# A change to a kernel

A Trainium2 kernel in Tile for eight cores. Each change is traced through the code before it is run; then its result is given, and at the end why.

## The inputs

From the reference program:

~~~python
D_MODEL = 1024
BATCH = 1
SEQ = 512
DEPTH = 2
GRID_W = 64
CTX_LEN = 256
N_MIXERS = 2
N_POOL_GROUPS = 4
POOL_WINDOWS = (2, 4, 8, 16)
POOL_GROUP_DIM = D_MODEL // N_POOL_GROUPS
HEAD_DIM = 128
N_Q_HEADS = D_MODEL // HEAD_DIM
N_KV_HEADS = 2
Q_PER_KV = N_Q_HEADS // N_KV_HEADS
QKV_DIM = (N_Q_HEADS + 2 * N_KV_HEADS) * HEAD_DIM
ROPE_THETA = 10000.0
Q_BLOCK = 128
D_FF = 4 * D_MODEL
N_MOD = 6
EPS = 1e-6
N_POOL_LAYERS = (DEPTH + 1) // 2
N_ATTN_LAYERS = DEPTH // 2
kernel_name = 'hybrid_pool_attn_dit_block'
_drawn_inputs = setup_float32
def setup_float32(seed: int = 0) -> dict:
    key = jax.random.key(0)
    ks = jax.random.split(key, 20)
    f32 = jnp.float32
    nrm = lambda k, shape: jax.random.normal(k, shape, f32)
    gain = lambda k, shape: 1.0 + 0.05 * nrm(k, shape)
    return {
        'x': nrm(ks[0], (BATCH, SEQ, D_MODEL)),
        'c': nrm(ks[1], (BATCH, D_MODEL)),
        'ctx': nrm(ks[2], (BATCH, CTX_LEN, D_MODEL)),
        'c_ctx': nrm(ks[3], (D_MODEL,)),
        'w_ada': nrm(ks[4], (DEPTH, D_MODEL, N_MOD * D_MODEL)) * (0.5 * D_MODEL ** -0.5),
        'b_ada': 0.01 * nrm(ks[5], (DEPTH, N_MOD * D_MODEL)),
        'g_mix_pre': gain(ks[6], (DEPTH, D_MODEL)),
        'g_mix_post': gain(ks[7], (DEPTH, D_MODEL)),
        'g_mlp_pre': gain(ks[8], (DEPTH, D_MODEL)),
        'g_mlp_post': gain(ks[9], (DEPTH, D_MODEL)),
        'w_pool': nrm(ks[10], (N_POOL_LAYERS, N_POOL_GROUPS, POOL_GROUP_DIM, POOL_GROUP_DIM)) * POOL_GROUP_DIM ** -0.5,
        'pool_scale': 1.0 + 0.1 * nrm(ks[11], (N_POOL_LAYERS, D_MODEL)),
        'w_qkv': nrm(ks[12], (N_ATTN_LAYERS, D_MODEL, QKV_DIM)) * D_MODEL ** -0.5,
        'g_q': gain(ks[13], (N_ATTN_LAYERS, HEAD_DIM)),
        'g_k': gain(ks[14], (N_ATTN_LAYERS, HEAD_DIM)),
        'w_o': nrm(ks[15], (N_ATTN_LAYERS, D_MODEL, D_MODEL)) * D_MODEL ** -0.5,
        'w_mlp_in': nrm(ks[16], (DEPTH, D_MODEL, D_FF)) * D_MODEL ** -0.5,
        'w_mlp_out': nrm(ks[17], (DEPTH, D_FF, D_MODEL)) * D_FF ** -0.5,
    }
def setup_float32(seed=0):
    import zlib
    import numpy as np
    out = dict(_drawn_inputs(seed))
    spreads = {}
    factors = {'g_mix_pre': 3.306, 'g_mix_post': 2.891, 'g_mlp_post': 2.846, 'g_q': 8.0, 'g_k': 8.0}
    for name, (base, spread) in spreads.items():
        noise = np.random.default_rng([zlib.crc32(name.encode()), seed]).standard_normal(out[name].shape)
        drawn = base * np.exp(spread * noise) if base else spread * noise
        out[name] = __import__('jax').numpy.asarray(drawn.astype(out[name].dtype))
    for name, factor in factors.items():
        out[name] = (out[name] * factor).astype(out[name].dtype)
    return out
def setup_inputs():
    return {k: jnp.asarray(v).astype(jnp.bfloat16) for k, v in setup_float32(0).items()}
~~~

## The kernel

This version passes the check below. Parts that the changes do not touch are left out, as marked.

~~~python
import numpy as np
import concourse.bass as bass
from concourse import mybir
N = 8
SLOTS = 15
BULK = 3
GRID_W = 64
WINDOWS = (2, 4, 8, 16)
def input_shard_spec():
    return {"w_ada": (None, None, ("core_a", "core_b", "hbm"))}
def _window_starts(p):
    return min(max(64 * p - 8, 0), 432), min(max(32 * p - 8, 0), 208)
def _pool_tables():
    t = np.zeros((N, 128, 480), np.float32)
    for p in range(N):
        for (start, rows, base, L, own, n, col) in (
            (_window_starts(p)[0], 80, 0, 512, 64 * p, 64, 0),
            (_window_starts(p)[1], 48, 80, 256, 32 * p, 32, 64),
        ):
            for i in range(n):
                tok = own + i
                for g, w in enumerate(WINDOWS):
# ... lines 23 to 28 left out
def _rope_tables():
    t = np.zeros((N, 128, 128), np.float32)
    inv = (10000.0 ** (-np.arange(0, 64, 2, dtype=np.float64) / 64))
    for p in range(N):
        tok = 64 * p + np.arange(64)
        row, col = tok // GRID_W, tok % GRID_W
        for d in range(128):
            ang = (row if d < 64 else col) * inv[d % 32]
            t[p, d, :64] = np.cos(ang)
            t[p, d, 64:] = np.sin(ang)
    return t
def _rotation():
    t = np.zeros((128, 128), np.float16)
    for d in range(128):
        if d % 64 < 32:
            t[d + 32, d] = -1.0
        else:
            t[d - 32, d] = 1.0
    return t
class _Order:
    def __init__(self, idle):
        self.now, self.at, self.tasks, self.idle = 0.0, {}, [], idle
    def add(self, prio, gen, ready=0.0):
        self.tasks.append([prio, gen, ready])
    def later(self, delay, fn):
        def once():
            fn()
            return
            yield
        self.tasks.append([-1, once(), self.now + delay])
    def event(self, key, delay):
        self.at[key] = self.now + delay
    def run(self):
        while self.tasks:
            when = lambda t: t[2] if isinstance(t[2], float) else self.at.get(t[2], 1e9)
            ready = [t for t in self.tasks if when(t) <= self.now]
            if ready:
                t = min(ready, key=lambda t: t[0])
            else:
                t = min(self.tasks, key=lambda t: (when(t), t[0]))
                assert when(t) < 1e9, [t[2] for t in self.tasks]
                self.idle(when(t) - self.now)
                self.now = when(t)
            try:
                got = next(t[1])
                t[2] = got if isinstance(got, tuple) else self.now + float(got)
            except StopIteration:
                self.tasks.remove(t)
def kernel(tc, ins, outs):
    nc = tc.nc
    bf, f16, f32 = mybir.dt.bfloat16, mybir.dt.float16, mybir.dt.float32
    A, Op, X = mybir.ActivationFunctionType, mybir.AluOpType, mybir.AxisListType.X
    out = outs[0]
    SCALE = 128.0 ** -0.5
# ... lines 83 to 91 left out
    ):
        def ps(tag, shape, dt=f32):
            return psum.tile(shape, dt, name=tag, tag=tag, bufs={"big": 3, "mid": 2, "acc": 2, "sml": 1}[tag])
        def wk(tag, shape, dt, bufs):
            return work.tile(shape, dt, name=tag, tag=tag, bufs=bufs)
        def idle(gap):
            count = int((gap - 0.2) / 0.09)
            if count > 0:
                t = ps("sml", [128, 128])
                for _ in range(count):
                    nc.tensor.matmul(t[:], lhsT=ones[:], rhs=neg[:], start=True, stop=True)
        order = _Order(idle)
        def mm(o, lhsT, rhs, start, stop):
            cols = 1
            for d in rhs.shape[1:]:
                cols *= d
            order.now += max(0.026, cols * 0.000513)
            nc.tensor.matmul(o, lhsT=lhsT, rhs=rhs, start=start, stop=stop)
        nc.scalar.preload_act_table_set("natural_log_exp_and_others")
        pid_sp = nc.sync.partition_id()
# ... lines 112 to 115 left out
        cv = one.tile([16, 128], bf, name="cv")
        nc.sync.dma_start(out=cv[0:8, :], in_=ins["c"][0].rearrange("(a b) -> a b", b=128))
        nc.scalar.dma_start(out=cv[8:16, :], in_=ins["c_ctx"][:].rearrange("(a b) -> a b", b=128))
        idb = one.tile([128, 128], bf, name="idb")
# ... lines 120 to 122 left out
        def load(dst, src, limit=True):
            d = nc.sync.dma_start(out=dst, in_=src)
            if limit and len(bulk) >= BULK:
                tc.add_manual_dep(d.ins, bulk[-BULK].ins.name, mybir.DependencyInfo(mybir.DependencyClass.Sync, mybir.DependencyReason.DATA), reason="queue depth")
            bulk.append(d)
        def slot(shape):
            return wts.tile(shape, bf, name="slot", tag="slot", bufs=SLOTS)
        def rows(src, parts, width):
            per = 2048 // width
            ts = []
            for k in range(0, parts, per):
                t = slot([128, per, width])
                for h in range(0, per, per // 2):
                    load(t[:, h : h + per // 2], src(k + h, per // 2).rearrange("(k p) f -> p k f", p=128))
                ts.append(t)
            return lambda k: ts[k // per][:, k % per]
        def load_ada(i, limit):
            ts = []
            for k in (0, 2, 4, 6):
                t = wts.tile([128, 2, 768], bf, name="ada", tag="ada", bufs=4)
                load(t[:], ins["w_ada"][i, k * 128 : (k + 2) * 128, :].rearrange("(k p) f -> p k f", p=128), limit)
                ts.append(t)
            return ts
        ada0 = load_ada(0, False)
        xs = one.tile([128, 1024], bf, name="xs")
# ... lines 148 to 150 left out
        v1 = one.tile([96, 128], bf, name="v1")
        nc.scalar.dma_start(out=v1[:], in_=ins["b_ada"][:, :].rearrange("l (a b) -> (l a) b", b=128))
        ptab = one.tile([128, 5, 96], f16, name="ptab")
        nc.scalar.dma_start(out=ptab[:], in_=pool_tab[bass.ds(pid_act, 1), :, :].rearrange("o p (g t) -> (o p) g t", g=5))
        v2 = one.tile([74, 128], bf, name="v2")
# ... lines 156 to 160 left out
        rope = one.tile([128, 2, 64], f32, name="rope")
        nc.scalar.dma_start(out=rope[:], in_=rope_tab[bass.ds(pid_act, 1), :, :].rearrange("o p (a f) -> (o p) a f", a=2))
        rot = one.tile([128, 128], f16, name="rot")
# ... lines 164 to 168 left out
        def load_in(i):
            win[i] = rows(lambda k, m: ins["w_mlp_in"][i, k * 128 : (k + m) * 128, bass.ds(pid_sp * 512, 512)], 8, 512)
        def load_out(i):
            wout[i] = rows(lambda k, m: ins["w_mlp_out"][i, bass.ds(pid_sp * 512 + k * 128, m * 128), :], 4, 1024)
        load_in(0)
        ada1 = load_ada(1, True)
        held = len(bulk)
# ... lines 176 to 181 left out
        ones = one.tile([128, 128], bf, name="ones")
        nc.vector.memset(ones[:], 1.0)
        neg = one.tile([128, 128], bf, name="neg")
        nc.vector.memset(neg[:], -1.0)
        eps = one.tile([128, 1], f32, name="eps")
        nc.vector.memset(eps[:], 1e-6)
        U3, U2 = (0, 1, 2), (0, 1)
        CH = {0: ((0, 4), (4, 8)), 1: ((0, 8),), 2: ((0, 8),)}
        mods_all = [one.tile([128, 8, 12], f32, name=f"mods_all{i}") for i in range(2)]
        mods_own = [one.tile([128, 12], f32, name=f"mods_own{i}") for i in range(2)]
        h_all = [{u: [one.tile([128, 8, (b - a) * n], f16, name=f"h_all{i}{u}{a}") for a, b in CH[u]] for u in us} for i, us in ((0, U3), (1, U2))]
        p_all = [{u: [one.tile([128, 8, 2 * n], bf, name=f"p_all{i}{u}{j}") for j in range(4)] for u in us} for i, us in ((0, U3), (1, U2))]
        k_all = [one.tile([128, 2, 8, n], f16, name=f"k_all{u}") for u in U3]
        v_all = [one.tile([128, 2, 8, n], bf, name=f"v_all{u}") for u in U3]
        o_all = [one.tile([128, 8, 256], bf, name=f"o_all{u}") for u in U2]
# ... lines 197 to 200 left out
        with tc.collective(replica_groups=[list(range(N))], shared_outs=[t[:] for t in shared], sems=48) as cc:
            sems = iter(cc.sems)
            def gather(dst, src, pattern="R p f -> S p R f"):
                s = next(sems)
                return s, cc.remote_dma_broadcast_einops(dst, src, remote_sem=s, repeat=pattern), dst
            def alltoall(dst, src):
                s = next(sems)
                return s, cc.remote_dma_broadcast_einops(dst, src, remote_sem=s, rearrange="R p S f -> S p R f"), dst
            def arrive(t):
                cc.wait_inc(t[0], t[1], acquire=[t[2]])
            def ada_mods(i, w):
                mp = ps("sml", [128, 6, 2, 2])
                for k in range(8):
                    for j in range(6):
                        mm(mp[:, j], w[k // 2][:, k % 2, j * 128 : (j + 1) * 128], sil[:, k], k == 0 and j == 0, k == 7 and j == 5)
                nc.vector.tensor_reduce(mods_own[i][:], mp[:].rearrange("p j c h -> p (j c) h"), axis=X, op=Op.add)
                return gather(mods_all[i][:], mods_own[i][:])
            with tc.manual_schedule(engines={mybir.EngineType.PE, mybir.EngineType.DVE}):
                cT_ps = ps("mid", [128, 16], bf)
                nc.tensor.transpose(cT_ps[:], cv[:], idb[0:16, 0:16])
                cT = one.tile([128, 16], f32, name="cT")
                nc.vector.tensor_copy(cT[:], cT_ps[:])
                sg = one.tile([128, 16], f32, name="sg")
# ... lines 224 to 227 left out
                sil = one.tile([128, 8, 2, 2], bf, name="sil")
# ... lines 229 to 231 left out
                b_ps = ps("mid", [128, 96], bf)
                nc.tensor.transpose(b_ps[:], v1[:], idb[0:96, 0:96])
                bT = one.tile([128, 2, 48], f32, name="bT")
# ... lines 235 to 238 left out
                g_ps = ps("mid", [128, 74], bf)
                nc.tensor.transpose(g_ps[:], v2[:], idb[0:74, 0:74])
                gT = one.tile([128, 74], f32, name="gT")
                nc.vector.tensor_copy(gT[:], g_ps[:])
                junk = one.tile([128, 1024], bf, name="junk")
                ss = one.tile([128, 1], f32, name="ss")
                sp = one.tile([128, 2], f32, name="sp")
# ... lines 246 to 249 left out
                nc.scalar.activation(ss[:], ss[:], A.Exp, scale=-0.5)
                nc.vector.tensor_scalar(out=ptab[:, 0:4, :], in0=ptab[:, 0:4, :], scalar1=ss[:], scalar2=None, op0=Op.mult)
                idle(2.1)
                pd = []
                for u in U3:
                    t = ps("big", [128, 8, 2, n])
# ... lines 256 to 259 left out
                psq = one.tile([128, 8, 128], bf, name="psq")
                ps2 = one.tile([128, 8], f32, name="ps2")
# ... lines 262 to 264 left out
            def gv(j, i):
                return gT[:, 16 * j + 8 * i : 16 * j + 8 * i + 8].unsqueeze(2).to_broadcast([128, 8, 2])
            def mod_vectors(i):
                arrive(mx_[i])
                mall = mods_all[i][:].rearrange("p r (j c) -> p (r j) c", c=2)
                v = {nm: one.tile([128, 8, 2], f32, name=f"{nm}_{i}") for nm in ("a1", "g1", "a2", "g2")}
                def plus(o, j, k=1):
                    nc.vector.tensor_tensor(o, mall[:, 8 * j : 8 * (j + k)], bT[:, i, 8 * j : 8 * (j + k)].unsqueeze(2).to_broadcast([128, 8 * k, 2]), op=Op.add)
                def times(nm, j):
                    nc.vector.tensor_tensor(v[nm][:], v[nm][:], gv(j, i), op=Op.mult)
                mv[i] = v
                plus(v["a1"][:], 1)
                times("a1", 0)
                yield
                plus(v["g1"][:], 2)
                times("g1", 1)
                if i == 0:
                    nc.vector.tensor_tensor(v["g1"][:], v["g1"][:], gT[:, 64:72].unsqueeze(2).to_broadcast([128, 8, 2]), op=Op.mult)
                plus(v["a2"][:], 4)
                times("a2", 2)
                v["s2"] = one.tile([128, 8, 2], f16, name=f"s2_{i}")
                plus(v["s2"][:], 3)
                plus(v["g2"][:], 5)
                times("g2", 3)
                if i == 1:
                    v["s1"] = one.tile([128, 8, 2], f32, name="s1_1")
                    plus(v["s1"][:], 0)
                    v["S1"] = one.tile([128, 2, 8, n], f16, name="S1")
                    for c in range(2):
                        nc.vector.tensor_copy(v["S1"][:, c], v["s1"][:, :, c].unsqueeze(2).to_broadcast([128, 8, n]))
            def col(v, u):
                return v[:, :, u // 2].unsqueeze(2).to_broadcast([128, 8, n])
            def stats(sq, lhsT=None):
                t = ps("sml", [128, n])
                for c in range(8):
                    mm(t[:], ones[:] if lhsT is None else lhsT[:, c], sq[:, c, :], c == 0, c == 7)
                r = wk("r", [128, n], f32, 3)
                nc.scalar.activation(r[:], t[:], A.Ln, scale=1.0 / 1024, bias=eps[:])
                nc.scalar.activation(r[:], r[:], A.Exp, scale=-0.5)
                return r[:].unsqueeze(1).to_broadcast([128, 8, n])
            def norm(src, g, u, lhsT=None):
                sq = wk("sq", [128, 8, n], bf, 3)
                nc.scalar.activation(sq[:], src, A.Square)
                z = wk("z", [128, 8, n], f32, 4)
                nc.vector.tensor_tensor(z[:], src, col(g, u), op=Op.mult)
                yield 0.65
                r = stats(sq, lhsT)
                return z, r
            def post_norm(u, y, g, xin, xout, lhsT=None):
                z, r = yield from norm(y, g, u, lhsT)
                nc.vector.tensor_tensor(z[:], z[:], r, op=Op.mult)
                nc.vector.tensor_tensor(xout, z[:], xin, op=Op.add)
            x1 = [one.tile([128, 8, n], f32, name=f"x1{u}") for u in U3]
            x2 = [one.tile([128, 8, n], f32, name=f"x2{u}") for u in U3]
            x3 = [one.tile([128, 8, n], f32, name=f"x3{u}") for u in U2]
            hx, px, kx, vx = {}, {}, {}, {}
            def mlp_input(i, u, x):
                z, r = yield from norm(x, mv[i]["a2"], u)
                if i == 0:
                    order.event(("stats", u), 0.0)
                hx[i, u] = []
                for (a, b), dst in zip(CH[u], h_all[i][u]):
                    h = wk(f"h{b - a}", [128, (b - a) * n], f16, 3)
                    nc.vector.tensor_tensor(h[:].rearrange("p (c t) -> p c t", t=n), z[:, a:b], r[:, a:b], op=Op.mult)
                    def send(dst=dst, h=h, b=b):
                        hx[i, u].append(gather(dst[:], h[:]))
                        if b == CH[u][0][1]:
                            order.event(("h", i, u), (2.0 if i == 0 else 1.4) + (0.0 if u == 0 else 0.9))
                        if (i, u, b) == (0, 0, 4):
                            hold.append(cc.last_trigger)
                    order.later(1.0 + 0.025 * b, send)
            hold = []
            def start(u):
                dT = wk("dT", [128, 8, n], f16, 3)
                nc.vector.tensor_tensor(dT[:], pd[u][:, :, 0], col(mv[0]["a1"], u), op=Op.mult)
                yield 0.45
                y = ps("mid" if u else "acc", [128, 8, n])
                for c in range(8):
                    g, e = c // 2, c % 2
                    for k in range(2):
                        mm(y[:, c], wpool[:, g, k, e * 128 : (e + 1) * 128], dT[:, 2 * g + k], k == 0, k == 1)
                yield from post_norm(u, y[:], mv[0]["g1"], pd[u][:, :, 1], x1[u][:], psq)
                yield 1.7
                yield from mlp_input(0, u, x1[u][:])
            bias = [one.tile([128, 4, 2], f32, name=f"bias{i}") for i in range(2)]
            def shift_bias(i):
                t = ps("sml", [128, 4, 2])
                for f in range(4):
                    for k in range(8):
                        mm(t[:, f], win[i](k)[:, f * 128 : (f + 1) * 128], mv[i]["s2"][:, k], k == 0, k == 7)
                nc.vector.tensor_copy(bias[i][:], t[:])
                yield 0.0
            def mlp(i, u):
                yield ("h", i, u)
                banks = [ps("big", [128, k, 8 * n]) for k in (2, 1, 1)]
                up = [banks[0][:, 0], banks[0][:, 1], banks[1][:, 0], banks[2][:, 0]]
                act = wk("act", [128, 4, 8 * n], bf, 2)
                def evac(f):
                    r = wk("relu", [128, 8 * n], f16, 3)
                    nc.scalar.activation(r[:], up[f], A.Relu, bias=bias[i][:, f, u // 2 : u // 2 + 1])
                    nc.vector.tensor_tensor(act[:, f], r[:], r[:], op=Op.mult)
                pieces = list(zip(CH[u], h_all[i][u], hx[i, u]))
                for j, ((a, b), t, x) in enumerate(pieces):
                    arrive(x)
                    hv = t[:].rearrange("p r (c t) -> p r c t", t=n)
                    for f in range(4):
                        for k in range(a, b):
                            mm(up[f].rearrange("p (r t) -> p r t", t=n), win[i](k)[:, f * 128 : (f + 1) * 128], hv[:, :, k - a, :],
                               k == 0 and f != 1, k == 7 and f != 0)
                        if b == 8 and f > 0:
                            for e in (0, 1) if f == 1 else (f,):
                                evac(e)
                        yield 0.0
                px[i, u] = []
                order.event(("up", i, u), 0.0)
                yield 0.0
                for j in range(4):
                    po = wk("po", [128, 8, 2, n], bf, 5)
                    dn = ps("mid", [128, 2, 8 * n])
                    for f in range(4):
                        for c in range(2):
                            mm(dn[:, c], wout[i](f)[:, (2 * j + c) * 128 : (2 * j + c + 1) * 128], act[:, f], f == 0 and c == 0, f == 3 and c == 1)
                    pov, dnv = po[:].rearrange("p r c t -> p c r t"), dn[:].rearrange("p c (r t) -> p c r t", t=n)
                    if j % 2 == 0:
                        nc.scalar.copy(pov, dnv)
                    else:
                        nc.vector.tensor_copy(pov, dnv)
                    def send(j=j, po=po):
                        px[i, u].append(alltoall(p_all[i][u][j][:], po[:].rearrange("p r c t -> p r (c t)")))
                        order.event(("p", i, u, j), 1.9 if i == 0 else 1.3)
                        if j == 3:
                            order.event(("sent", i, u), 0.0)
                    order.later(0.85, send)
                    yield 0.0
            def sum_parts(i, u):
                yield ("p", i, u, 0)
                m = ps("acc", [128, 8, n])
                for j in range(4):
                    yield ("p", i, u, j)
                    arrive(px[i, u][j])
                    for r in range(8):
                        mm(m[:, 2 * j : 2 * j + 2].rearrange("p c t -> p (c t)"), idb[:], p_all[i][u][j][:, r, :], r == 0, r == 7)
                return m
            gcos = one.tile([128, 2, 64], f32, name="gcos")
            rq = one.tile([128, 2, 128], f16, name="rq")
            def head_consts():
                for j in range(2):
                    nc.vector.tensor_scalar(out=rq[:, j], in0=rot[:], scalar1=gT[:, 72 + j : 73 + j], scalar2=None, op0=Op.mult)
                    nc.vector.tensor_scalar(out=gcos[:, j], in0=rope[:, 0], scalar1=gT[:, 72 + j : 73 + j], scalar2=None, op0=Op.mult)
                yield 0.0
            def head_norm(src, heads):
                w = heads * n
                sq = wk("sq", [128, 256], bf, 3)[:, 0:w]
                nc.scalar.activation(sq, src, A.Square)
                yield 0.45 if heads == 2 else 0.65
                t = ps("mid", [128, w])
                mm(t[:], ones[:], sq, True, True)
                r = wk("hr", [128, 256], f32, 2)[:, 0:w]
                nc.scalar.activation(r, t[:], A.Ln, scale=1.0 / 128, bias=eps[:])
                nc.scalar.activation(r, r, A.Exp, scale=-0.5)
                qn = wk("qn", [128, 256], f16, 2)[:, 0:w]
                nc.vector.tensor_tensor(qn, src, r, op=Op.mult)
                return qn
            def rotate(qn, heads, j, u, out_t):
                w = heads * n
                rp = ps("mid", [128, w])
                mm(rp[:], rq[:, j], qn, True, True)
                sl = slice(n * u, n * u + n)
                t1 = wk("t1", [128, 256], f32, 2)[:, 0:w].rearrange("p (h t) -> p h t", t=n)
                nc.vector.tensor_tensor(t1, qn.rearrange("p (h t) -> p h t", t=n), gcos[:, j, sl].unsqueeze(1).to_broadcast([128, heads, n]), op=Op.mult)
                t2 = wk("t2", [128, 256], f32, 2)[:, 0:w].rearrange("p (h t) -> p h t", t=n)
                nc.vector.tensor_tensor(t2, rp[:].rearrange("p (h t) -> p h t", t=n), rope[:, 1, sl].unsqueeze(1).to_broadcast([128, heads, n]), op=Op.mult)
                nc.vector.tensor_tensor(out_t, t1, t2, op=Op.add)
            h1 = [one.tile([128, 8, n], f16, name=f"h1{u}") for u in U3]
            qT = [one.tile([128, 8, n], f16, name=f"qT{u}") for u in U2]
            vt = [one.tile([128, 2, 2, 128], bf, name=f"vt{u}") for u in U3]
            def middle(u):
                m = yield from sum_parts(0, u)
                yield from post_norm(u, m[:], mv[0]["g2"], x1[u][:], x2[u][:])
                yield 1.7
                yield ("mv", 1)
                z, r = yield from norm(x2[u][:], mv[1]["a1"], u)
                hz = wk("hz", [128, 8, n], f16, 2)
                nc.vector.tensor_tensor(hz[:], z[:], r, op=Op.mult)
                nc.vector.tensor_tensor(h1[u][:], hz[:], mv[1]["S1"][:, u // 2], op=Op.add)
                order.event(("h1", u), 1.7)
            def keys_values(u):
                yield ("h1", u)
                kv = ps("big", [128, 4, n])
                for j in (2, 3, 0, 1):
                    for k in range(8):
                        mm(kv[:, j], wkv(k)[:, j * 128 : (j + 1) * 128], h1[u][:, k], k == 0, k == 7)
                vo = wk("vo", [128, 2, n], bf, 2)
                nc.scalar.copy(vo[:], kv[:, 2:4])
                def send_v():
                    vx[u] = gather(v_all[u][:], vo[:], "R p h t -> S p h R t")
                    order.event(("v", u), 2.2)
                order.later(0.5, send_v)
                order.event(("kv", u), 0.1)
                kn = yield from head_norm(kv[:, 0:2].rearrange("p h t -> p (h t)"), 2)
                ko = wk("ko", [128, 2, n], f16, 2)
                if u < 2:
                    yield 1.1
                    rotate(kn, 2, 1, u, ko[:])
                else:
                    nc.vector.tensor_scalar(out=ko[:].rearrange("p h t -> p (h t)"), in0=kn, scalar1=gT[:, 73:74], scalar2=None, op0=Op.mult)
                yield 0.7 if u < 2 else 1.2
                kx[u] = gather(k_all[u][:], ko[:], "R p h t -> S p h R t")
                order.event(("k", u), 2.1)
            def queries(u):
                yield ("h1", u)
                q = ps("big", [128, 8, n])
                for j in range(8):
                    for k in range(8):
                        mm(q[:, j], wq(k)[:, j * 128 : (j + 1) * 128], h1[u][:, k], k == 0, k == 7)
                    if j % 2:
                        yield 0.0
                qn = yield from head_norm(q[:].rearrange("p h t -> p (h t)"), 8)
                yield 1.6
                rotate(qn, 8, 0, u, qT[u][:])
                order.event(("q", u), 1.3)
            def values(u):
                yield ("v", u)
                arrive(vx[u])
                t = ps("mid", [128, 2, 2, 128], bf)
                for hk in range(2):
                    for j in range(2):
                        nc.tensor.transpose(t[:, hk, j], v_all[u][:, hk, 4 * j : 4 * j + 4].rearrange("p r t -> p (r t)"), idb[:])
                nc.vector.tensor_copy(vt[u][:], t[:])
            mxs = one.tile([128, 2, 2, 2], f32, name="mxs")
            mq = one.tile([128, 4], f32, name="mq")
            dg = one.tile([128, 4, 128], bf, name="dg")
            def qtile(u, hk):
                return qT[u][:, 4 * hk : 4 * hk + 4].rearrange("p h t -> p (h t)")
            def keys(ku, hk):
                return k_all[ku][:, hk].rearrange("p r t -> p (r t)")
            def maxima():
                yield ("kv", 2)
                yield ("k", 0)
                arrive(kx[0])
                yield ("k", 1)
                arrive(kx[1])
                for u in U2:
                    yield ("q", u)
                    for hk in range(2):
                        s = ps("big", [128, 2, 256])
                        for ku in range(2):
                            mm(s[:, ku], qtile(u, hk), keys(ku, hk), True, True)
                        nc.vector.reduce_max(mxs[:, u, hk, 0:1], s[:].rearrange("p a b -> p (a b)"), axis=X)
                        yield 0.0
                yield ("k", 2)
                arrive(kx[2])
                with tc.manual_schedule(engines={mybir.EngineType.DVE}):
                    for u in U2:
                        s = ps("big", [128, 2, 256])
                        for hk in range(2):
                            mm(s[:, hk], qtile(u, hk), keys(2, hk), True, True)
                        for hk in range(2):
                            t = 2 * u + hk
                            nc.vector.reduce_max(mxs[:, u, hk, 1:2], s[:, hk], axis=X)
                            nc.vector.tensor_tensor(mq[:, t : t + 1], mxs[:, u, hk, 0:1], mxs[:, u, hk, 1:2], op=Op.max)
                            nc.vector.tensor_scalar(out=dg[:, t], in0=idb[:], scalar1=mq[:, t : t + 1], scalar2=None, op0=Op.mult)
                            order.event(("m", u, hk), 0.9 + 0.65 * t)
            def attend(u):
                yield ("m", u, 0)
                pT = wk("pT", [128, 2, 6, 128], f16, 2)
                for hk in range(2):
                    yield ("m", u, hk)
                    s = ps("big", [128, 4, 128])
                    for c in range(4):
                        mm(s[:, c], k_all[c // 2][:, hk, 4 * (c % 2) : 4 * (c % 2) + 4].rearrange("p r t -> p (r t)"), qtile(u, hk), True, False)
                        mm(s[:, c], neg[:], dg[:, 2 * u + hk], False, True)
                    nc.scalar.activation(pT[:, hk, 0:4], s[:], A.Exp, scale=SCALE)
                s = ps("big", [128, 2, 2, 128])
                for hk in range(2):
                    for c in range(2):
                        mm(s[:, hk, c], k_all[2][:, hk, 4 * c : 4 * c + 4].rearrange("p r t -> p (r t)"), qtile(u, hk), True, False)
                        mm(s[:, hk, c], neg[:], dg[:, 2 * u + hk], False, True)
                nc.scalar.activation(pT[:, :, 4:6], s[:], A.Exp, scale=SCALE)
                yield 0.9
                o = ps("mid", [128, 2, 2, 128])
                for hk in range(2):
                    for a in range(2):
                        for c in range(6):
                            mm(o[:, a, hk], ones[:] if a else vt[c // 2][:, hk, c % 2], pT[:, hk, c], c == 0, c == 5)
                rs = wk("rs", [128, 256], f32, 2)
                nc.scalar.activation(rs[:], o[:, 1].rearrange("p h q -> p (h q)"), A.Ln)
                nc.scalar.activation(rs[:], rs[:], A.Exp, scale=-1.0)
                oT = wk("oT", [128, 8, n], bf, 2)
                nc.vector.tensor_tensor(oT[:].rearrange("p h t -> p (h t)"), o[:, 0].rearrange("p h q -> p (h q)"), rs[:], op=Op.mult)
                yield 1.3
                y = ps("acc", [128, 8, n])
                for c in range(8):
                    for h in range(8):
                        mm(y[:, c], wo(h)[:, c * 128 : (c + 1) * 128], oT[:, h], h == 0, h == 7)
                    if c % 2:
                        yield 0.0
                yield from post_norm(u, y[:], mv[1]["g1"], x2[u][:], x3[u][:])
                yield 1.7
                yield from mlp_input(1, u, x3[u][:])
            def final(u):
                m = yield from sum_parts(1, u)
                x4 = wk("x4", [128, 8, n], bf, 2)
                yield from post_norm(u, m[:], mv[1]["g2"], x3[u][:], x4[:])
                yield 1.7
                if u == 0:
                    yield ("sent", 1, 1)
                f = ps("acc", [128, 256], bf)
                for c in range(8):
                    nc.tensor.transpose(f[32 * (c // 2) : 32 * (c // 2) + 32, (c % 2) * 128 : (c % 2) * 128 + 128], x4[:, c], idb[:])
                oo = wk("oo", [128, 256], bf, 2)
                nc.vector.tensor_copy(oo[:], f[:])
                yield 0.5
                arrive(gather(o_all[u][:], oo[:]))
                for q in range(4):
                    eng = nc.sync if q % 2 == 0 else nc.scalar
                    eng.dma_start(
                        out=out[0, :, q * 256 : q * 256 + 256].rearrange("(r w t) f -> w t r f", w=2, t=n)[u],
                        in_=o_all[u][32 * q : 32 * q + 32])
            def vectors(i):
                if i == 1:
                    yield ("up", 0, 0)
                    mx_[1] = ada_mods(1, ada1)
                    yield 6.0
                yield from ((0.0 for _ in mod_vectors(i)))
                order.event(("mv", 1), 0.0)
            first = mod_vectors(0)
            next(first)
            order.now = 11.9
            def rest():
                for _ in first:
                    pass
                yield 0.9
                yield from head_consts()
                yield ("stats", 0)
                yield from shift_bias(0)
            order.add(0, start(0), 11.5)
            order.add(1, start(1), 11.51)
            order.add(3, rest(), 11.505)
            order.add(2, start(2), 11.52)
            order.add(3.5, vectors(1), 11.5)
            for u in U3:
                order.add(30 + u, mlp(0, u), 11.5)
                order.add(6 - u, middle(u), 11.5)
                order.add(4 if u == 2 else 40.1 + u / 8, keys_values(u), 11.5)
                order.add(44 + u, values(u), 11.5)
            for u in U2:
                order.add(42 + u, queries(u), 11.5)
                order.add(8 + u, attend(u), 11.5)
                order.add(40 + u, mlp(1, u), 11.5)
                order.add(46 + u if u == 0 else 39, final(u), 11.5)
            order.add(7, maxima(), 11.5)
            def late_bias():
                yield ("kv", 2)
                yield from shift_bias(1)
            order.add(45.5, late_bias(), 11.5)
            with tc.manual_schedule(engines={mybir.EngineType.PE}):
                order.run()
~~~

## The check

Each version is built for the chip and then run in the instruction-level simulator with its race detector on. The run must end, and the outputs must be finite and agree with the reference within bounds. A version can fail by a data race, a semaphore race, a deadlock, NaN or inf, wrong values, a read of memory that it has not written, or a refusal by the build. The simulator fills memory that was never written with NaN and refuses most reads of bytes that still belong to an earlier tile. Tile gives a tile its slot at its first write; tiles of one tag take their slots in the order in which the code first writes them, while other ready work may be reordered; a deadlock over slots is found when the kernel is built.

## Change 1, to the kernel above

~~~diff
--- before.py
+++ after.py
@@ -46,8 +46,14 @@
             t[d - 32, d] = 1.0
     return t
 class _Order:
+    TICK, PHASE = 3.413, 1.51
     def __init__(self, idle):
-        self.now, self.at, self.tasks, self.idle = 0.0, {}, [], idle
+        self.now, self.at, self.tasks, self.idle, self.cols = 0.0, {}, [], idle, {}
+    def matmul(self, cols):
+        t = int((self.now - self.PHASE) / self.TICK)
+        warm = [self.cols.get(t - k, 0) >= 3060 for k in (1, 2)]
+        self.cols[t] = self.cols.get(t, 0) + cols
+        return max(0.0265, cols * ((0.000513 if warm[1] else 0.000417) if warm[0] else 0.000833))
     def add(self, prio, gen, ready=0.0):
         self.tasks.append([prio, gen, ready])
     def later(self, delay, fn):
@@ -94,18 +100,25 @@
             return psum.tile(shape, dt, name=tag, tag=tag, bufs={"big": 3, "mid": 2, "acc": 2, "sml": 1}[tag])
         def wk(tag, shape, dt, bufs):
             return work.tile(shape, dt, name=tag, tag=tag, bufs=bufs)
+        spare = [None]
         def idle(gap):
-            count = int((gap - 0.2) / 0.09)
-            if count > 0:
-                t = ps("sml", [128, 128])
-                for _ in range(count):
-                    nc.tensor.matmul(t[:], lhsT=ones[:], rhs=neg[:], start=True, stop=True)
+            end = order.now + gap - 0.15
+            if gap < 0.3:
+                return
+            if spare[0] is None:
+                spare[0] = ps("sml", [128, 160])
+            while order.now < end:
+                order.now += order.matmul(128)
+                nc.tensor.matmul(spare[0][:, 32:160], lhsT=ones[:], rhs=neg[:], start=True, stop=True)
+        def stat_tile():
+            t, spare[0] = spare[0], None
+            return ps("sml", [128, 160]) if t is None else t
         order = _Order(idle)
         def mm(o, lhsT, rhs, start, stop):
             cols = 1
             for d in rhs.shape[1:]:
                 cols *= d
-            order.now += max(0.026, cols * 0.000513)
+            order.now += order.matmul(cols)
             nc.tensor.matmul(o, lhsT=lhsT, rhs=rhs, start=start, stop=stop)
         nc.scalar.preload_act_table_set("natural_log_exp_and_others")
         pid_sp = nc.sync.partition_id()
@@ -209,11 +222,12 @@
             def arrive(t):
                 cc.wait_inc(t[0], t[1], acquire=[t[2]])
             def ada_mods(i, w):
-                mp = ps("sml", [128, 6, 2, 2])
+                t = stat_tile()
+                mp = t[:, 0:24].rearrange("p (j c h) -> p j c h", j=6, c=2)
                 for k in range(8):
                     for j in range(6):
                         mm(mp[:, j], w[k // 2][:, k % 2, j * 128 : (j + 1) * 128], sil[:, k], k == 0 and j == 0, k == 7 and j == 5)
-                nc.vector.tensor_reduce(mods_own[i][:], mp[:].rearrange("p j c h -> p (j c) h"), axis=X, op=Op.add)
+                nc.vector.tensor_reduce(mods_own[i][:], t[:, 0:24].rearrange("p (j h) -> p j h", h=2), axis=X, op=Op.add)
                 return gather(mods_all[i][:], mods_own[i][:])
             with tc.manual_schedule(engines={mybir.EngineType.PE, mybir.EngineType.DVE}):
                 cT_ps = ps("mid", [128, 16], bf)
@@ -249,7 +263,8 @@
                 nc.scalar.activation(ss[:], ss[:], A.Ln, scale=1.0 / 1024, bias=eps[:])
                 nc.scalar.activation(ss[:], ss[:], A.Exp, scale=-0.5)
                 nc.vector.tensor_scalar(out=ptab[:, 0:4, :], in0=ptab[:, 0:4, :], scalar1=ss[:], scalar2=None, op0=Op.mult)
-                idle(2.1)
+                order.now = 8.9
+                idle(2.35)
                 pd = []
                 for u in U3:
                     t = ps("big", [128, 8, 2, n])
@@ -295,11 +310,11 @@
             def col(v, u):
                 return v[:, :, u // 2].unsqueeze(2).to_broadcast([128, 8, n])
             def stats(sq, lhsT=None):
-                t = ps("sml", [128, n])
+                t = stat_tile()[:, 0:n]
                 for c in range(8):
-                    mm(t[:], ones[:] if lhsT is None else lhsT[:, c], sq[:, c, :], c == 0, c == 7)
+                    mm(t, ones[:] if lhsT is None else lhsT[:, c], sq[:, c, :], c == 0, c == 7)
                 r = wk("r", [128, n], f32, 3)
-                nc.scalar.activation(r[:], t[:], A.Ln, scale=1.0 / 1024, bias=eps[:])
+                nc.scalar.activation(r[:], t, A.Ln, scale=1.0 / 1024, bias=eps[:])
                 nc.scalar.activation(r[:], r[:], A.Exp, scale=-0.5)
                 return r[:].unsqueeze(1).to_broadcast([128, 8, n])
             def norm(src, g, u, lhsT=None):
@@ -307,7 +322,7 @@
                 nc.scalar.activation(sq[:], src, A.Square)
                 z = wk("z", [128, 8, n], f32, 4)
                 nc.vector.tensor_tensor(z[:], src, col(g, u), op=Op.mult)
-                yield 0.65
+                yield 0.6
                 r = stats(sq, lhsT)
                 return z, r
             def post_norm(u, y, g, xin, xout, lhsT=None):
@@ -329,30 +344,30 @@
                     def send(dst=dst, h=h, b=b):
                         hx[i, u].append(gather(dst[:], h[:]))
                         if b == CH[u][0][1]:
-                            order.event(("h", i, u), (2.0 if i == 0 else 1.4) + (0.0 if u == 0 else 0.9))
+                            order.event(("h", i, u), (1.9 if i == 0 else 1.5) + (0.0 if u == 0 else 0.9))
                         if (i, u, b) == (0, 0, 4):
                             hold.append(cc.last_trigger)
-                    order.later(1.0 + 0.025 * b, send)
+                    order.later(1.0 + 0.05 * (b - 4), send)
             hold = []
             def start(u):
                 dT = wk("dT", [128, 8, n], f16, 3)
                 nc.vector.tensor_tensor(dT[:], pd[u][:, :, 0], col(mv[0]["a1"], u), op=Op.mult)
-                yield 0.45
+                yield 0.6
                 y = ps("mid" if u else "acc", [128, 8, n])
                 for c in range(8):
                     g, e = c // 2, c % 2
                     for k in range(2):
                         mm(y[:, c], wpool[:, g, k, e * 128 : (e + 1) * 128], dT[:, 2 * g + k], k == 0, k == 1)
                 yield from post_norm(u, y[:], mv[0]["g1"], pd[u][:, :, 1], x1[u][:], psq)
-                yield 1.7
+                yield 1.55
                 yield from mlp_input(0, u, x1[u][:])
             bias = [one.tile([128, 4, 2], f32, name=f"bias{i}") for i in range(2)]
             def shift_bias(i):
-                t = ps("sml", [128, 4, 2])
+                t = stat_tile()[:, 0:8].rearrange("p (f c) -> p f c", c=2)
                 for f in range(4):
                     for k in range(8):
                         mm(t[:, f], win[i](k)[:, f * 128 : (f + 1) * 128], mv[i]["s2"][:, k], k == 0, k == 7)
-                nc.vector.tensor_copy(bias[i][:], t[:])
+                nc.vector.tensor_copy(bias[i][:], t)
                 yield 0.0
             def mlp(i, u):
                 yield ("h", i, u)
@@ -416,7 +431,7 @@
                 w = heads * n
                 sq = wk("sq", [128, 256], bf, 3)[:, 0:w]
                 nc.scalar.activation(sq, src, A.Square)
-                yield 0.45 if heads == 2 else 0.65
+                yield 0.45 if heads == 2 else 0.6
                 t = ps("mid", [128, w])
                 mm(t[:], ones[:], sq, True, True)
                 r = wk("hr", [128, 256], f32, 2)[:, 0:w]
@@ -441,13 +456,13 @@
             def middle(u):
                 m = yield from sum_parts(0, u)
                 yield from post_norm(u, m[:], mv[0]["g2"], x1[u][:], x2[u][:])
-                yield 1.7
+                yield 1.55
                 yield ("mv", 1)
                 z, r = yield from norm(x2[u][:], mv[1]["a1"], u)
                 hz = wk("hz", [128, 8, n], f16, 2)
                 nc.vector.tensor_tensor(hz[:], z[:], r, op=Op.mult)
                 nc.vector.tensor_tensor(h1[u][:], hz[:], mv[1]["S1"][:, u // 2], op=Op.add)
-                order.event(("h1", u), 1.7)
+                order.event(("h1", u), 1.6)
             def keys_values(u):
                 yield ("h1", u)
                 kv = ps("big", [128, 4, n])
@@ -458,8 +473,8 @@
                 nc.scalar.copy(vo[:], kv[:, 2:4])
                 def send_v():
                     vx[u] = gather(v_all[u][:], vo[:], "R p h t -> S p h R t")
-                    order.event(("v", u), 2.2)
-                order.later(0.5, send_v)
+                    order.event(("v", u), 1.6)
+                order.later(0.4, send_v)
                 order.event(("kv", u), 0.1)
                 kn = yield from head_norm(kv[:, 0:2].rearrange("p h t -> p (h t)"), 2)
                 ko = wk("ko", [128, 2, n], f16, 2)
@@ -468,11 +483,14 @@
                     rotate(kn, 2, 1, u, ko[:])
                 else:
                     nc.vector.tensor_scalar(out=ko[:].rearrange("p h t -> p (h t)"), in0=kn, scalar1=gT[:, 73:74], scalar2=None, op0=Op.mult)
-                yield 0.7 if u < 2 else 1.2
+                yield 0.6 if u < 2 else 1.2
+                order.event(("ko", u), 0.0)
                 kx[u] = gather(k_all[u][:], ko[:], "R p h t -> S p h R t")
-                order.event(("k", u), 2.1)
+                order.event(("k", u), 1.25 if u == 2 else 1.8)
             def queries(u):
                 yield ("h1", u)
+                if u == 1:
+                    yield ("ko", 2)
                 q = ps("big", [128, 8, n])
                 for j in range(8):
                     for k in range(8):
@@ -482,15 +500,16 @@
                 qn = yield from head_norm(q[:].rearrange("p h t -> p (h t)"), 8)
                 yield 1.6
                 rotate(qn, 8, 0, u, qT[u][:])
-                order.event(("q", u), 1.3)
+                order.event(("q", u), 1.15)
             def values(u):
+                yield ("ko", 2)
                 yield ("v", u)
                 arrive(vx[u])
                 t = ps("mid", [128, 2, 2, 128], bf)
                 for hk in range(2):
                     for j in range(2):
                         nc.tensor.transpose(t[:, hk, j], v_all[u][:, hk, 4 * j : 4 * j + 4].rearrange("p r t -> p (r t)"), idb[:])
-                nc.vector.tensor_copy(vt[u][:], t[:])
+                nc.scalar.copy(vt[u][:], t[:])
             mxs = one.tile([128, 2, 2, 2], f32, name="mxs")
             mq = one.tile([128, 4], f32, name="mq")
             dg = one.tile([128, 4, 128], bf, name="dg")
@@ -498,33 +517,32 @@
                 return qT[u][:, 4 * hk : 4 * hk + 4].rearrange("p h t -> p (h t)")
             def keys(ku, hk):
                 return k_all[ku][:, hk].rearrange("p r t -> p (r t)")
-            def maxima():
-                yield ("kv", 2)
-                yield ("k", 0)
-                arrive(kx[0])
-                yield ("k", 1)
-                arrive(kx[1])
-                for u in U2:
-                    yield ("q", u)
+            def maxima(u):
+                yield ("ko", 2)
+                for ku in range(2):
+                    yield ("k", ku)
+                    if u == 0:
+                        arrive(kx[ku])
+                yield ("q", u)
+                for hk in range(2):
+                    s = ps("big", [128, 2, 256])
+                    for ku in range(2):
+                        mm(s[:, ku], qtile(u, hk), keys(ku, hk), True, True)
+                    nc.vector.reduce_max(mxs[:, u, hk, 0:1], s[:].rearrange("p a b -> p (a b)"), axis=X)
+                    yield 0.0
+                yield ("k", 2)
+                if u == 0:
+                    arrive(kx[2])
+                with tc.manual_schedule(engines={mybir.EngineType.DVE}):
+                    s = ps("big", [128, 2, 256])
                     for hk in range(2):
-                        s = ps("big", [128, 2, 256])
-                        for ku in range(2):
-                            mm(s[:, ku], qtile(u, hk), keys(ku, hk), True, True)
-                        nc.vector.reduce_max(mxs[:, u, hk, 0:1], s[:].rearrange("p a b -> p (a b)"), axis=X)
-                        yield 0.0
-                yield ("k", 2)
-                arrive(kx[2])
-                with tc.manual_schedule(engines={mybir.EngineType.DVE}):
-                    for u in U2:
-                        s = ps("big", [128, 2, 256])
-                        for hk in range(2):
-                            mm(s[:, hk], qtile(u, hk), keys(2, hk), True, True)
-                        for hk in range(2):
-                            t = 2 * u + hk
-                            nc.vector.reduce_max(mxs[:, u, hk, 1:2], s[:, hk], axis=X)
-                            nc.vector.tensor_tensor(mq[:, t : t + 1], mxs[:, u, hk, 0:1], mxs[:, u, hk, 1:2], op=Op.max)
-                            nc.vector.tensor_scalar(out=dg[:, t], in0=idb[:], scalar1=mq[:, t : t + 1], scalar2=None, op0=Op.mult)
-                            order.event(("m", u, hk), 0.9 + 0.65 * t)
+                        mm(s[:, hk], qtile(u, hk), keys(2, hk), True, True)
+                    for hk in range(2):
+                        t = 2 * u + hk
+                        nc.vector.reduce_max(mxs[:, u, hk, 1:2], s[:, hk], axis=X)
+                        nc.vector.tensor_tensor(mq[:, t : t + 1], mxs[:, u, hk, 0:1], mxs[:, u, hk, 1:2], op=Op.max)
+                        nc.vector.tensor_scalar(out=dg[:, t], in0=idb[:], scalar1=mq[:, t : t + 1], scalar2=None, op0=Op.mult)
+                        order.event(("m", u, hk), 1.15 + 0.82 * hk)
             def attend(u):
                 yield ("m", u, 0)
                 pT = wk("pT", [128, 2, 6, 128], f16, 2)
@@ -541,18 +559,20 @@
                         mm(s[:, hk, c], k_all[2][:, hk, 4 * c : 4 * c + 4].rearrange("p r t -> p (r t)"), qtile(u, hk), True, False)
                         mm(s[:, hk, c], neg[:], dg[:, 2 * u + hk], False, True)
                 nc.scalar.activation(pT[:, :, 4:6], s[:], A.Exp, scale=SCALE)
+                yield 0.85
+                o, l = ps("mid", [128, 2, 128]), ps("mid", [128, 2, 128])
+                for hk in range(2):
+                    for c in range(6):
+                        mm(l[:, hk], ones[:], pT[:, hk, c], c == 0, c == 5)
+                rs = wk("rs", [128, 256], f32, 2)
+                nc.scalar.activation(rs[:], l[:].rearrange("p h q -> p (h q)"), A.Ln)
+                nc.scalar.activation(rs[:], rs[:], A.Exp, scale=-1.0)
+                for hk in range(2):
+                    for c in range(6):
+                        mm(o[:, hk], vt[c // 2][:, hk, c % 2], pT[:, hk, c], c == 0, c == 5)
+                oT = wk("oT", [128, 8, n], bf, 2)
+                nc.vector.tensor_tensor(oT[:].rearrange("p h t -> p (h t)"), o[:].rearrange("p h q -> p (h q)"), rs[:], op=Op.mult)
                 yield 0.9
-                o = ps("mid", [128, 2, 2, 128])
-                for hk in range(2):
-                    for a in range(2):
-                        for c in range(6):
-                            mm(o[:, a, hk], ones[:] if a else vt[c // 2][:, hk, c % 2], pT[:, hk, c], c == 0, c == 5)
-                rs = wk("rs", [128, 256], f32, 2)
-                nc.scalar.activation(rs[:], o[:, 1].rearrange("p h q -> p (h q)"), A.Ln)
-                nc.scalar.activation(rs[:], rs[:], A.Exp, scale=-1.0)
-                oT = wk("oT", [128, 8, n], bf, 2)
-                nc.vector.tensor_tensor(oT[:].rearrange("p h t -> p (h t)"), o[:, 0].rearrange("p h q -> p (h q)"), rs[:], op=Op.mult)
-                yield 1.3
                 y = ps("acc", [128, 8, n])
                 for c in range(8):
                     for h in range(8):
@@ -560,23 +580,23 @@
                     if c % 2:
                         yield 0.0
                 yield from post_norm(u, y[:], mv[1]["g1"], x2[u][:], x3[u][:])
-                yield 1.7
+                yield 1.55
                 yield from mlp_input(1, u, x3[u][:])
             def final(u):
                 m = yield from sum_parts(1, u)
                 x4 = wk("x4", [128, 8, n], bf, 2)
                 yield from post_norm(u, m[:], mv[1]["g2"], x3[u][:], x4[:])
                 yield 1.7
-                if u == 0:
-                    yield ("sent", 1, 1)
                 f = ps("acc", [128, 256], bf)
                 for c in range(8):
                     nc.tensor.transpose(f[32 * (c // 2) : 32 * (c // 2) + 32, (c % 2) * 128 : (c % 2) * 128 + 128], x4[:, c], idb[:])
                 oo = wk("oo", [128, 256], bf, 2)
                 nc.vector.tensor_copy(oo[:], f[:])
-                yield 0.5
-                arrive(gather(o_all[u][:], oo[:]))
+                yield 0.45
+                sent = [gather(o_all[u][64 * a : 64 * a + 64], oo[64 * a : 64 * a + 64]) for a in range(2)]
                 for q in range(4):
+                    if q % 2 == 0:
+                        arrive(sent[q // 2])
                     eng = nc.sync if q % 2 == 0 else nc.scalar
                     eng.dma_start(
                         out=out[0, :, q * 256 : q * 256 + 256].rearrange("(r w t) f -> w t r f", w=2, t=n)[u],
@@ -590,7 +610,6 @@
                 order.event(("mv", 1), 0.0)
             first = mod_vectors(0)
             next(first)
-            order.now = 11.9
             def rest():
                 for _ in first:
                     pass
@@ -598,25 +617,26 @@
                 yield from head_consts()
                 yield ("stats", 0)
                 yield from shift_bias(0)
-            order.add(0, start(0), 11.5)
-            order.add(1, start(1), 11.51)
-            order.add(3, rest(), 11.505)
-            order.add(2, start(2), 11.52)
-            order.add(3.5, vectors(1), 11.5)
+            t0 = 11.75
+            order.add(0, start(0), t0)
+            order.add(1, start(1), t0 + 0.01)
+            order.add(3, rest(), t0 + 0.005)
+            order.add(2, start(2), t0 + 0.02)
+            order.add(3.5, vectors(1), t0)
             for u in U3:
-                order.add(30 + u, mlp(0, u), 11.5)
-                order.add(6 - u, middle(u), 11.5)
-                order.add(4 if u == 2 else 40.1 + u / 8, keys_values(u), 11.5)
-                order.add(44 + u, values(u), 11.5)
+                order.add(30 + u, mlp(0, u), t0)
+                order.add(9 - u, middle(u), t0)
+                order.add(4 if u == 2 else 50 + u, keys_values(u), t0)
+                order.add(53, values(u), t0)
             for u in U2:
-                order.add(42 + u, queries(u), 11.5)
-                order.add(8 + u, attend(u), 11.5)
-                order.add(40 + u, mlp(1, u), 11.5)
-                order.add(46 + u if u == 0 else 39, final(u), 11.5)
-            order.add(7, maxima(), 11.5)
+                order.add(52 + 2 * u, queries(u), t0)
+                order.add(5 + 15 * u, maxima(u), t0)
+                order.add(6 + 15 * u, attend(u), t0)
+                order.add(40 + u, mlp(1, u), t0)
+                order.add(39 - u, final(u), t0)
             def late_bias():
-                yield ("kv", 2)
+                yield ("m", 0, 1)
                 yield from shift_bias(1)
-            order.add(45.5, late_bias(), 11.5)
+            order.add(55, late_bias(), t0)
             with tc.manual_schedule(engines={mybir.EngineType.PE}):
                 order.run()
~~~

### Trace

1. Hunks in diff order.
 - `_Order` gains `cols` and `matmul`, a clock model that emits no instruction itself.
 - `idle` keeps one persistent `sml` tile in `spare[0]`, shape [128,160], and writes columns 32:160. `stat_tile` hands it over. `mm` uses the new clock.
 - `ada_mods`, `stats` and `shift_bias` take columns 0:24, 0:n and 0:8 of that tile.
 - `order.now = 8.9` and `idle(2.35)` replace `idle(2.1)`; delays change.
 - `queries(1)` and `values` wait on the new event `("ko", 2)`. `values` copies with ScalarE.
 - `maxima` becomes `maxima(u)`.
 - `attend` splits `o` into two `mid` tiles, `o` and `l`.
 - `final` sends two 64-partition gathers and loses the `("sent",1,1)` wait.
 - Priorities are rewritten and `late_bias` waits on `("m",0,1)`.

2. PSUM size. [128,160] f32 is 640 bytes, so one bank. The banks are big 3, mid 2, acc 2, sml 1, which makes 8. The new `o` and `l` are [128,2,128] f32, 1 KiB each, inside `mid`. Nothing grows.

3. Can a filler write reach a statistic while it is read? `t, spare[0] = spare[0], None` drops the handle before the first `mm`. The loop of eight matmuls has no `yield`, so no `idle` falls inside it. The next `idle` makes a fresh `ps("sml", ...)`, and with bufs=1 its first write waits for the Ln that reads the old tile. ScalarE and PE are therefore never in that bank together.

4. Are the accumulate bits right after fillers? The Trainium skill's PSUM page says a `first_mm` matmul clears the bits of the whole bank in the quadrants it writes, leaving the data. In `ada_mods` the start is only at k=0, j=0; columns 4 to 23 then find clear bits and overwrite. `stats` starts at c=0. `shift_bias` starts for each f, each group finished before the next. Readers touch only 0:24, 0:32 and 0:8, all written. The reduce view is [128,12,2] into `mods_own` [128,12], as before.

5. Can holding `spare` deadlock the single `sml` slot? A second `sml` tile made while `spare` is set would wait for one whose last accessor is later on PE. Every printed user now goes through `stat_tile` or `idle`. Lines 256 to 264 are left out, so a direct use there cannot be excluded; the printed lines use `big` for `pd`.

6. The clock. From 8.9, `end` is 11.1; each filler adds at most 0.107, so the fillers leave the clock below 11.25. In `run`, the filler stops at least 0.04 before `when`, so time never goes back. At now=0, `int(-0.44)` is 0. No task waits on a removed event: `ko`, `k`, `q`, `m`, `up`, `stats` and `mv` all have setters.

7. `pieces = list(zip(CH[u], h_all[i][u], hx[i, u]))` needs both sends appended. For u=0 they run at 1.0 and 1.2, while the `h` event is at 1.0+1.9 or 1.0+1.5. Both are in the list. For u=1 the single send sets the event itself.

8. `maxima(1)` skips its `arrive`. Does `maxima(0)` always precede it? `queries(0)` has no `ko` wait and priority 52; `queries(1)` waits for `("ko",2)` at 54. `("q",0)` comes first, and priority 5 beats 20. The same holds after `("k",2)`. So `arrive(kx[0..2])` stands ahead of every read of `k_all`, attends included.

9. Slots of `big`. `mlp` opens three across yields, so another `big` user inserted on PE midway would wait for later PE work. In layer 0, `maxima` needs `ko(2)`, hence all of `mlp(0,2)`. `keys_values(0)` at 50 cannot preempt 32, whose yields of 0.0 keep it ready. With kv(0), kv(1) and q(0), the matmul burst of kv(1) outlasts the 0.45 yield and kv(0) resumes first, so likely at most two are open when kv(2) comes.

10. In layer 1 the question is whether `attend(1)`, priority 21, can cut into `mlp(1,0)`, priority 40. Let T be `ko(2)`.
 - `k(2)` is at T+1.25, `m(0,1)` near T+3.5, the scores of `attend(0)` end near T+4.6, `l` and `o` near T+7, its projection near T+9.6.
 - Two statistics, 1.55, 1.0 and 1.5 put `h(1,0)` near T+15.4.
 - `queries(1)` finishes matmuls near T+3, rotates near T+7, sets `q` near T+8.2. `maxima(1)` ends near T+10.3, `m(1,1)` is near T+12.4, and the scores of `attend(1)` end near T+13.5.
 That is about 2 microseconds clear. The order is fixed in Python, so it is not a matter of hardware timing, but the estimate is rough.

11. Are `vt` and `bias[1]` written before being read in code order? `values(0..2)` become ready at T to T+0.3 and beat `queries(1)`; `attend(0)` reads near T+5.4. `late_bias` at 55 is ready near T+3.5, finds the gap near T+4.6, takes about 0.85, and `mlp(1,0)` reads at T+15. Both precede.

12. `attend`: `l` is written first, then `o`. Each takes a `mid` slot whose previous reader is issued without an intervening yield, so PE waits only for ScalarE or VectorE. The Ln on `l` overlaps matmuls into `o` in another bank. `oT` multiplies one PSUM input with SBUF `rs`, which is legal.

13. `acc` has two slots. `final(0)` frees `m` after Square and the multiply, before its `f`. `final(0)` inside `mlp(1,1)` uses `acc` and `sml`, not `big`. The ScalarE copy in `values` reads PSUM bf16 and writes SBUF, which is legal.

14. `final` semaphores: mods 2, h 4+3, p 12+8, v 3, k 3, output 4, total 39 of 48. The halves are o_all[0:64] and [64:128]; q=0,1 read partitions 0 to 63 after `sent[0]`, q=2,3 read 64 to 127 after `sent[1]`. Both sends stand before either wait and each has its own semaphore, so every core posts before it waits.

15. Weighing: no data, bit or semaphore fault was found. The riskiest new access is the shared `spare` bank, closed by `spare[0] = None` with bufs=1. The remaining exposure is a slot cycle, through `big` in step 10 or unseen `sml` use. The forecast is a pass, with deadlock the likeliest alternative.

Verdict before the run: it passes the check (chance of passing: 77 in 100).

### Result

The version passed the check.

## Why change 1 passed

A near version deadlocked:

~~~text
concourse.bass_interp.DeadlockException: Deadlock detected!
Tile slot_200 (needed by I-201, InstDMACopy from kernel.py::137) is waiting for a slot of tag 'slot' (without tag= or offset=, a tile's tag is its name) of pool 'wts' (bufs=15); all of that tag's slots are held by slot_147, slot_150, slot_161, slot_164, slot_167, slot_170, slot_173, slot_176, slot_179, slot_182, slot_185, slot_188, slot_191, slot_194, slot_197.
Tile sml_741 (needed by I-742, InstMatmult from kernel.py::122) is waiting for a slot of tag 'sml' (without tag= or offset=, a tile's tag is its name) of pool 'psum' (bufs=1); all of that tag's slots are held by sml_669.
[cut]
~~~

From that version to this one:

~~~diff
--- before.py
+++ after.py
@@ -223,9 +223,10 @@
                 cc.wait_inc(t[0], t[1], acquire=[t[2]])
             def ada_mods(i, w):
-                mp = ps("sml", [128, 6, 2, 2])
+                t = stat_tile()
+                mp = t[:, 0:24].rearrange("p (j c h) -> p j c h", j=6, c=2)
                 for k in range(8):
                     for j in range(6):
                         mm(mp[:, j], w[k // 2][:, k % 2, j * 128 : (j + 1) * 128], sil[:, k], k == 0 and j == 0, k == 7 and j == 5)
-                nc.vector.tensor_reduce(mods_own[i][:], mp[:].rearrange("p j c h -> p (j c) h"), axis=X, op=Op.add)
+                nc.vector.tensor_reduce(mods_own[i][:], t[:, 0:24].rearrange("p (j h) -> p j h", h=2), axis=X, op=Op.add)
                 return gather(mods_all[i][:], mods_own[i][:])
             with tc.manual_schedule(engines={mybir.EngineType.PE, mybir.EngineType.DVE}):
@@ -363,9 +364,9 @@
             bias = [one.tile([128, 4, 2], f32, name=f"bias{i}") for i in range(2)]
             def shift_bias(i):
-                t = ps("sml", [128, 4, 2])
+                t = stat_tile()[:, 0:8].rearrange("p (f c) -> p f c", c=2)
                 for f in range(4):
                     for k in range(8):
                         mm(t[:, f], win[i](k)[:, f * 128 : (f + 1) * 128], mv[i]["s2"][:, k], k == 0, k == 7)
-                nc.vector.tensor_copy(bias[i][:], t[:])
+                nc.vector.tensor_copy(bias[i][:], t)
                 yield 0.0
             def mlp(i, u):
~~~

The weakest place is the single `sml` slot. `idle` now leaves a tile open in `spare[0]` between calls, and later fillers write it again. PE runs in code order under `tc.manual_schedule`, so a second `sml` tile first written while `spare[0]` is set waits for a tile whose later PE accesses sit behind that very write. `bufs` for `sml` is 1, so nothing else can serve it. The line that keeps this right is `t, spare[0] = spare[0], None` in `stat_tile`: the next user takes over the open tile and closes the handle. It protects only if every user goes through it.

In the near version `ada_mods` and `shift_bias` still called `ps("sml", ...)`, and the build reported that `sml_741`, needed by the `InstMatmult` I-742, waits while `sml_669` holds the slot. `sml_669` is likely the spare tile, and I-742 likely the first matmul in one of those two functions; the message does not say which. The `slot_200` wait likely follows, since stalled PE work releases no weights. That version gave no program.

The deciding rules are `bufs` in the code and Tile's slot assignment at first write. Sharing also needs correct bits: `start` at the first matmul that each user issues in the bank clears the bits that the fillers left, since a `first_mm` matmul clears the bits of the whole bank in the quadrants it writes, as the Trainium skill's PSUM page states.

On a chip. No chip run of this version is shown, and a pass in the simulator leaves that open.

The trace in hindsight. Step 5 decided it: it names the open `spare` tile as the slot hazard and closes it by every printed user going through `stat_tile` or `idle`. The near version's deadlock confirms that hazard. Step 15 credits `spare[0] = None` with bufs=1 for the shared bank; the near version had that line too and deadlocked, so routing all callers through it is what mattered.

False in step 5: "Lines 256 to 264 are left out"; the lines that allocate `psq` and `ps2` are printed between two omitted ranges.

The sums in steps 2, 6, 7 and 14 recount: 640 bytes, 8 banks, 11.1, 2.9 and 2.5, 39 semaphores. Steps 9 to 11 rest on estimated times; the pass settles the `big` and write-order doubts, and the doubt over unseen `sml` users.

To carry over. When a change keeps a one-slot tile open across calls on an engine issued in code order, check that every other user of that tag takes over the open tile instead of allocating its own.
